# A change to a kernel

A Trainium2 kernel in raw Bass. Each change is traced through the code before it is run; then its result is given, and at the end why.

## The inputs

From the reference program:

~~~python
D_MODEL = 1024
BATCH = 1
SEQ = 512
DEPTH = 1
POOL_WINDOWS = (2, 4, 8, 16)
POOL_GROUPS = len(POOL_WINDOWS)
POOL_WIDTH = D_MODEL
POOL_GROUP = POOL_WIDTH // POOL_GROUPS
SGU_CHUNK = 128
SGU_WIDTH = D_MODEL
SGU_HEADS = 8
SGU_HEAD_DIM = SGU_WIDTH // SGU_HEADS
N_BRANCHES = 2
IN_WIDTH = POOL_WIDTH + 2 * SGU_WIDTH + N_BRANCHES * D_MODEL
D_FF = 2816
CONV_WIDTH = 3
PLE_DIM = 256
EPS = 1e-6
DEPTH_2 = 2
N_MIXERS = 2
A_HEADS = 16
A_KV_HEADS = 2
A_HEAD_DIM = 64
WINDOW = 128
BLOCK = 128
NUM_BUCKETS = 32
MAX_DISTANCE = 128
B_HEADS = 16
Q_LORA = 256
KV_LORA = 128
QK_NOPE = 64
QK_ROPE = 32
V_DIM = 64
ROPE_BASE = 10000.0
NEG = -1e30
N_A_LAYERS = (DEPTH_2 + 1) // 2
N_B_LAYERS = DEPTH_2 // 2
A_IN_COLS = (A_HEADS + 2 * A_KV_HEADS) * A_HEAD_DIM
B_IN_COLS = Q_LORA + KV_LORA + QK_ROPE
_drawn_inputs = setup_inputs
def setup_inputs(seed=0):
    out = dict(first_inputs(seed))
    for name, value in second_inputs(seed + 1).items():
        if name != "x":
            out[name + "_2"] = value
    return out
def setup_inputs(seed=0):
    import zlib
    import numpy as np
    out = dict(_drawn_inputs(seed))
    spreads = {}
    factors = {'sgu_norm': 8.0,
     'b_spatial': 3.188,
     'conv_b': 3.411,
     'ple_norm': 6.614,
     'a_q_gain_2': 6.822,
     'a_k_gain_2': 6.367,
     'a_sinks_2': 3.137,
     'b_q_norm_2': 8.0,
     'b_kv_norm_2': 5.158,
     'b_q_gain_2': 8.0,
     'b_k_gain_2': 7.998}
    for name, (base, spread) in spreads.items():
        noise = np.random.default_rng([zlib.crc32(name.encode()), seed]).standard_normal(out[name].shape)
        drawn = base * np.exp(spread * noise) if base else spread * noise
        out[name] = __import__('jax').numpy.asarray(drawn.astype(out[name].dtype))
    for name, factor in factors.items():
        out[name] = (out[name] * factor).astype(out[name].dtype)
    return out
~~~

## The kernel

This version passes the check below. Parts that the changes do not touch are left out, as marked.

~~~python
import math
from contextlib import ExitStack
import numpy as np
import concourse.bass as bass
from concourse import mybir
F32 = mybir.dt.float32
F32R = mybir.dt.float32r
BF16 = mybir.dt.bfloat16
I32 = mybir.dt.int32
ALU = mybir.AluOpType
ACT = mybir.ActivationFunctionType
AX = mybir.AxisListType
T, D, DFF = 512, 1024, 2816
# ... lines 14 to 27 left out
    def at(self, name):
        if name in self.events:
            return self.events[name]
        assert not self.final, name
        return None, 0
# ... lines 33 to 40 left out
    def up(self, *names, free=None):
        self.n += self.step
        event = (self.sem, self.n)
        if not self.table.final:
            for name in names:
                assert name not in self.table.events, name
                self.table.events[name] = event
            for name in free if isinstance(free, list) else [free] if free else []:
                self.table.vacant.setdefault(name, []).append(event)
        self.table.latest[self.engine] = event
        return self.sem, self.step
# ... lines 52 to 54 left out
    def wait_ge(self, sem, value):
        if value and self.known.get(sem.name, 0) < value:
            self.known[sem.name] = value
            self.e.wait_ge(sem, value)
# ... lines 59 to 63 left out
class Ring:
    def __init__(self, slots, home, before):
        self.slots, self.home, self.before = list(slots), home, before
        self.holder, self.i = [None] * len(slots), -1
    def take(self, name):
        assert name not in self.home, name
        self.i = (self.i + 1) % len(self.slots)
        self.home[name], self.before[name] = self.slots[self.i], self.holder[self.i]
        self.holder[self.i] = name
        return name
    def part(self, k):
        other = Ring(self.slots[-k:], self.home, self.before)
        other.holder = self.holder[-k:]
        self.slots, self.holder, self.i = self.slots[:-k], self.holder[:-k], -1
        return other
    def join(self, other):
        self.slots, self.holder = self.slots + other.slots, self.holder + other.holder
# ... lines 81 to 128 left out
        tiles.append((name, i, square(wi, 8, 256 * i) if name == "aq" else rows4(a["a_w_out_2"][0], i)))
# ... lines 130 to 143 left out
def order(tiles):
    steps, home, before = [], {}, {}
    banks, tmps = Ring(range(8), home, before), Ring(range(3), home, before)
# ... lines 147 to 150 left out
    def do(*step):
        steps.append(step)
# ... lines 153 to 192 left out
    def scale(names):
# ... lines 194 to 215 left out
    def norm_begin(nver, R, steps_at=(0, 1)):
        do("mark", ("norm", nver))
        now["norm"] = nver
        def first():
# ... lines 220 to 228 left out
    def norm_begin_twice(nver, R):
        do("mark", ("norm", nver))
        now["norm"] = nver
        def first():
# ... lines 233 to 246 left out
    def norm_begin_rows(nver):
        do("mark", ("norm", nver))
        now["norm"] = nver
        def first():
# ... lines 251 to 253 left out
    def ffn(tag, kind, nver=None, after=None, after_base=0, mid=None):
# ... lines 255 to 351 left out
    zeds.slots, zeds.holder = zeds.slots + [3], zeds.holder + [None]
# ... lines 353 to 372 left out
    zeds.slots, zeds.holder = zeds.slots[:1], zeds.holder[:1]
    tmps.join(zeds)
    def gate_tile(tag, i, ring=None):
# ... lines 376 to 406 left out
    banks.i = -1
# ... lines 408 to 552 left out
def out_partial(name, src, bases, keys, ring, next_tile, norm_step, add_x, do, after=None, sums=None, late=8):
    units = [(j, c) for j in range(4) for c in range(8)]
    held = {}
    def run(n):
        for j, c in units[:n]:
            base = bases[j % len(bases)]
            if c == 0:
                held[j] = next_tile(name, j, 1)
            b = ring.take((name, j, c))
            do("dense", b, held[j], 0, 2, src, keys(), base, c, None)
            norm_step()
            add_x(c, b, 1.0)
            for x in [c - 1] * (j == 3 and c > 0) + [c] * (j == 3 and c == 7):
                if after:
                    after(x)
                if x < late:
                    sums(x)
            if c == 7:
                do("used", held[j])
        del units[:n]
    return run
def attend_a_order(steps, banks, tmps, next_tile, norm_step, hkeys, pv, xv, h_new, h_pair, stats, add_x, do, dense):
# ... lines 575 to 579 left out
        norm_step()
        tmps.take(("t_akv", half))
        do("a_kv", half)
    do("used", n_kv)
    do("a_k_norm")
# ... lines 585 to 595 stand in the diff
    def q_out(u):
        g, b = u // 4, u % 4
        tmps.take(("t_aq", g, b))
        do("a_q_out", g, b)
    def q_turn(g):
        for hp in range(2):
            banks.take(("a_qt", g, hp))
            do("a_q_turn", g, hp)
    def turns(h):
        slot = 4 + 2 * (h % 2)
        for m in range(2):
            turned.take(("a_t", h, m))
# ... lines 608 to 611 left out
    def values(h):
        slot = 4 + 2 * (h % 2)
        if h % 2 == 0:
            summed.take(("a_o", h // 2))
# ... lines 616 to 620 left out
    for u in range(4):
        q_product(u)
        q_out(u)
    do("a_q_norm", 0)
    q_product(4)
# ... lines 626 to 642 stand in the diff
            do("a_scores", i)
            do("a_soft", i)
            if i + 2 < 16:
# ... lines 646 to 659 stand in the diff
            do("a_exp", i)
            do("a_norm", i)
        if i >= LV and (i - LV) % 2:
            attended((i - LV) // 2)
        if i >= LO:
# ... lines 665 to 671 stand in the diff
    do("b_begin")
    third = tmps.part(2)
    def latent(i, n):
        banks.take(("b_c", i))
        (third if i < 2 else tmps).take(("t_bc", i))
# ... lines 677 to 744 left out
    scored, turned, summed = banks.part(3), banks.part(2), banks.part(1)
# ... lines 746 to 755 left out
        for part in range(3) if i < 16 else ():
# ... lines 757 to 792 left out
    for ring in (scored, turned, summed):
# ... lines 794 to 801 left out
def build(nc, a, out, ctx):
# ... lines 803 to 806 left out
    at, maybe = table.at, table.maybe
# ... lines 808 to 811 left out
    steps, home, before = order(tiles)
    X = sb("X", [128, 8, T])
    Hh, Hl = sb("Hh", [128, 8, T], F32R), sb("Hl", [128, 8, T], F32R)
    Ph, Pl = sb("Ph", [128, 16, T], F32R), sb("Pl", [128, 16, T], F32R)
# ... lines 816 to 837 left out
    gq_a, gk_a, gq_b, gk_b = sm[:, 5:6], sm[:, 6:7], sm[:, 7:8], sm[:, 8:9]
# ... lines 839 to 844 left out
    rs4 = sm[:, 132:136]
# ... lines 846 to 849 left out
    bank_full = signal("pe", "s_bank_full")
    w_hi, pair_hi, act_out = signal("act", "s_w_hi"), signal("act", "s_pair_hi"), signal("act", "s_act_out")
    w_lo, pair_lo, dve_out = signal("dve", "s_w_lo"), signal("dve", "s_pair_lo"), signal("dve", "s_dve_out")
    x_new = signal("dve", "s_x_new")
    w_lo_pool, pool_out = signal("pool", "s_w_lo_pool"), signal("pool", "s_pool_out")
    landed = {n: signal("dma", "d_" + n, 16) for n in (
        "x0", "x1", "par0", "par", "sm", "pos", "pos2", "rb", "ws", "p", "fill", "bw", "out", "bias0", "bias1", "raw0", "raw1")}
    def f(ap):
        return ap.bitcast(F32)
    def bank(name):
        return BANK[home[name]][:, :]
# ... lines 861 to 880 left out
    def mflat(a0, a1):
        return M[:, a0:a1, :].rearrange("p a b -> p (a b)")
# ... lines 883 to 890 left out
    vh, vl = (W[:, 0:8, :].rearrange("p a b -> p (a b)").rearrange("p (n d) -> p n d", n=4) for W in (Ph, Pl))
# ... lines 892 to 895 left out
    BND = [LOWEST] + [float(b) for b in bucket_bounds()]
    GU = 32
    Gv = M[:, 0:4, :].rearrange("p a b -> p (a b)").bitcast(BF16).rearrange("p (q u) -> p q u", q=128)
    acc = Z[:, :].rearrange("p (q u) -> p q u", u=GU)
    steps_h = pki[:, 0:288].bitcast(BF16).rearrange("p (j c) -> p j c", j=3)
# ... lines 901 to 906 stand in the diff
    SEG = [(0, 128), (128, 384), (384, 640), (640, 896)]
    TURNED = [((0, 0), (0, 1), (1, 1), (1, 2)), ((2, 2), (2, 3), (3, 3))]
# ... lines 909 to 915 stand in the diff
    ssq, rq, rms = small[:, 16:32], small[:, 32:48], small[:, 64:80]
    def pflat(W, a, b):
        return W[:, :, :].rearrange("p a b -> p (a b)")[:, a:b]
    kr = krt[:, :].rearrange("p (n d) -> p n d", n=4)
    krot, kr_t0, kr_t1 = (pki[:, 128 * i:128 * i + 128].bitcast(F32).rearrange("p (n d) -> p n d", n=4) for i in range(3))
# ... lines 921 to 925 left out
    qts = [x.rearrange("p (n h d) -> p n h d", n=4, h=2) for x in (mflat(0, 3)[:, 0:768], mflat(0, 3)[:, 768:1536])]
    kts = [x.rearrange("p (n h d) -> p n h d", n=4, h=2) for x in (mflat(3, 6)[:, 0:768], mflat(3, 6)[:, 768:1536])]
    QK = [[(Hh[:, 4 + 2 * x + e, :], Hl[:, 4 + 2 * x + e, :]) for e in range(2)] for x in range(2)]
    PT = [[[pflat(W, 1536 + 1280 * y + z0, 1536 + 1280 * y + z1) for W in (Ph, Pl)]
           for z0, z1 in ((0, 512), (512, 1024), (1024, 1280))] for y in range(2)]
    vB = [[pflat(W, 4096 + 768 * x, 4864 + 768 * x).rearrange("p (n w) -> p n w", n=4) for W in (Ph, Pl)]
          for x in range(4)]
    OB = [(Hh[:, c, :], Hl[:, c, :]) for c in range(4)] + [(Ph[:, q, :], Pl[:, q, :]) for q in (14, 15, 0, 1)]
# ... lines 934 to 953 left out
    def pe_program(pe):
        mm, turn = pe.e.matmul, pe.e.transpose
        def mm3(o, lh, ll, rh, rl, start, stop):
            mm(o, ll, rh, start=start, stop=False)
            mm(o, lh, rl, start=False, stop=False)
            return mm(o, lh, rh, start=False, stop=stop)
# ... lines 960 to 963 left out
        def four(o, src, part=128):
            for n in range(4):
                last = turn(o[0:part, 128 * n:128 * n + 128], src(n), ident[:, :])
            return last
# ... lines 968 to 975 left out
        for kind, *s in steps:
# ... lines 977 to 982 left out
            elif kind == "gains":
# ... lines 984 to 986 left out
                turn(o[:, 0:8], stage[0:8, 0:128], ident[0:8, 0:8]).then_inc(*bank_full.up(("b_gains",)))
            elif kind == "params":
# ... lines 989 to 993 left out
                ins.then_inc(*bank_full.up(("b_par",)))
# ... lines 995 to 1000 left out
            elif kind == "x_in":
# ... lines 1002 to 1005 left out
                four(o, lambda n: xm[:, n, 128 * c:128 * c + 128] if n < 3 else Z[:, 128 * c:128 * c + 128]).then_inc(
                    *bank_full.up(("b_xin", c)))
            elif kind == "dense":
# ... lines 1009 to 1014 left out
                for k in range(K):
                    pe.wait_ge(*at(keys[base + k]))
                    ins = mm3(o, wh[:, k, cc], wl[:, k, cc], xh[:, base + k, :], xl[:, base + k, :], k == 0, k == K - 1)
                    if frees:
                        ins.then_inc(*bank_full.up(("h_read", frees, k), *([b] if k == K - 1 else [])))
                if not frees:
                    ins.then_inc(*bank_full.up(b))
            elif kind == "dense_wide":
# ... lines 1023 to 1026 left out
                for k0, k1 in ((0, K - 2), (K - 2, K)):
                    for c, b in enumerate(names):
# ... lines 1029 to 1034 left out
                        if k1 == K:
                            ins.then_inc(*bank_full.up(b))
            elif kind == "dense_wpool":
# ... lines 1038 to 1045 left out
                ins.then_inc(*bank_full.up(b))
            elif kind in ("norm_cols", "norm_rows"):
# ... lines 1048 to 1052 left out
                ins.then_inc(*bank_full.up(("b_cols", nv)))
            elif kind == "norm2_cols":
# ... lines 1055 to 1062 left out
                ins.then_inc(*bank_full.up(("b_cols", nv)))
            elif kind == "norm_spread":
# ... lines 1065 to 1067 left out
                mm(o, ones[:, :], tmp(("t_diag", nv)), start=True, stop=True).then_inc(
                    *bank_full.up(("b_spread", nv), free=("t_diag", nv)))
            elif kind == "norm2_x":
# ... lines 1071 to 1073 left out
                mm(o, ones[:, :], tmp(("t_diag1", nv)), start=True, stop=True).then_inc(
# ... lines 1075 to 1081 left out
            elif kind == "ws_turn":
                for half in range(2):
# ... lines 1084 to 1087 left out
                    ins.then_inc(*bank_full.up(("b_ws", half)))
            elif kind == "mix":
# ... lines 1090 to 1096 left out
                ins.then_inc(*bank_full.up(("b_mix", h)))
            elif kind == "turn_p":
# ... lines 1099 to 1101 left out
                four(o, lambda n: pm[:, n, 128 * c:128 * c + 128]).then_inc(*bank_full.up(("b_p", c)))
            elif kind == "bias_sum":
# ... lines 1104 to 1107 left out
                for half in range(2):
                    q0 = 64 * half + 16 * v
                    for j in range(3):
                        ins = mm(o, steps_h[:, j, 64 - 64 * half:192 - 64 * half],
                                 Gv[:, q0:q0 + 16, :].rearrange("p q u -> p (q u)"), start=(half, j) == (0, 0),
                                 stop=(half, j) == (1, 2))
                ins.then_inc(*bank_full.up(("b_bias", ch, v)))
            elif kind == "out_tile":
                i, v0, v1 = s
                for c, ver in enumerate((v0, v1)):
                    o = vacant(("b_out", i, c))
                    pe.wait_ge(*at(("x", ver, 2 * i + c)))
                    four(o, lambda n: X[:, 2 * i + c, 128 * n:128 * n + 128]).then_inc(*bank_full.up(("b_out", i, c)))
            elif kind == "a_kv_product":
# ... lines 1122 to 1124 left out
                project(o, weights(n, 0), 0, 256, (2 * half, 2 * half + 1), 256, 8, (Hh, Hl), keys).then_inc(
                    *bank_full.up(("akv", half)))
            elif kind == "a_q":
                g, b, n, keys = s
                o = vacant(("aq", g, b))
                pe.wait_ge(*at(("w_lo", n)))
                project(o, weights(n, 0), 0, 256, (b,), 256, 8, (Hh, Hl), keys).then_inc(*bank_full.up(("aq", g, b)))
            elif kind == "a_k_turn":
                g, = s
                pe.wait_ge(*at("a_kd"))
                o = vacant(("a_kt", g))
                four(o, lambda n: kd[:, n, g, :, :].rearrange("p u d -> p (u d)")).then_inc(*bank_full.up(("a_kt", g)))
            elif kind == "a_q_turn":
# ... lines 1138 to 1149 stand in the diff
                    o = vacant(("a_s", h, m))
# ... lines 1151 to 1157 stand in the diff
                S = SS[h % 3]
                pe.wait_ge(*at(("a_scaled", h)))
                o = vacant(("a_t", h, m))
                for i, (j, n) in enumerate(TURNED[m]):
                    z = SEG[n][0] + 128 * (j - max(n - 1, 0))
                    ins = turn(o[:, 128 * i:128 * i + 128], S[:, z:z + 128], ident[:, :])
                ins.then_inc(*bank_full.up(("a_t", h, m)))
            elif kind == "a_values":
# ... lines 1166 to 1172 left out
                half = slice(0, 128) if odd else slice(64, 192)
                for j in (0, 2, 1, 3):
                    _, m, z, w, q0 = SPAN[j]
                    ins = mm3(o[:, q0:q0 + w], vP[0][:, j, kv, half], vP[1][:, j, kv, half], Ph[:, slot + m, z:z + w],
                              Pl[:, slot + m, z:z + w], not odd and j == 0, bool(odd and j == 3))
                ins.then_inc(*bank_full.up(("a_v", h)))
            elif kind == "b_latent":
# ... lines 1180 to 1183 left out
                cc = slice(0, 128) if i == 2 else slice(128 * i, 128 * i + 128)
# ... lines 1185 to 1187 left out
                ins.then_inc(*bank_full.up(("b_c", i)))
            elif kind == "b_kr":
# ... lines 1190 to 1195 left out
                ins.then_inc(*bank_full.up(("b_kr",)))
            elif kind == "b_sumsq":
# ... lines 1198 to 1206 left out
                ins.then_inc(*bank_full.up(("b_sumsq", e), free=[("t_bc", i) for i in rows]))
            elif kind == "b_kr_turn":
# ... lines 1209 to 1212 left out
                ins.then_inc(*bank_full.up(("b_krt",), free=("t_kr",)))
            elif kind == "b_unit":
# ... lines 1215 to 1224 left out
                ins.then_inc(*bank_full.up(("b_u", g, u)))
            elif kind == "b_qk":
# ... lines 1227 to 1231 left out
                four(o, lambda n: src[x][:, n, hl, :], 96).then_inc(*bank_full.up((name, h)))
            elif kind == "b_scores":
# ... lines 1234 to 1238 left out
                for n, z in PARTS_B[part]:
                    L, qs = 128 * (n + 1), slice(128 * n, 128 * n + 128)
# ... lines 1241 to 1243 left out
                ins.then_inc(*bank_full.up(("b_s", h, part)))
            elif kind == "b_turns":
# ... lines 1246 to 1251 left out
                ins.then_inc(*bank_full.up(("b_t", h, part), free=[("t_e", 2), ("t_e", 3)] if (h, part) == (14, 2) else ()))
            elif kind == "b_values":
# ... lines 1254 to 1268 left out
                ins.then_inc(*bank_full.up(("b_v", h)))
            elif kind == "b_out":
# ... lines 1271 to 1279 left out
                ins.then_inc(*bank_full.up(b))
    def act_program(act):
        run = act.e.activation
# ... lines 1283 to 1289 left out
        for kind, *s in steps:
# ... lines 1291 to 1327 left out
            elif kind == "stats2":
                c, xver = s
                act.wait_ge(*at(("x", xver, c)))
                if c == 0:
                    all_gone("sgu_done")
                    act.wait_ge(*at("pk"))
                    run(SQ2, X[:, c, :], ACT.Square, scale=gain("final_norm", c)).then_inc(
                        *act_out.up(("sq2", 0), ("x_sq2", xver, c)))
                else:
                    run(vacant(("t_sq2", c)), X[:, c, :], ACT.Square, scale=gain("final_norm", c)).then_inc(
                        *act_out.up(("sq2_in", c), ("x_sq2", xver, c)))
            elif kind == "norm_spread":
# ... lines 1340 to 1344 left out
                run(RVIEW[R], bank(("b_spread", nv)), ACT.Copy).then_inc(
                    *act_out.up(("R", nv), free=("b_spread", nv)))
            elif kind == "pool":
# ... lines 1348 to 1350 left out
                run(Ph[:, q, :], tmp(("t_pool", g, c, 0)), ACT.Copy).then_inc(*pair_hi.up(("p_hi", q, s[2])))
            elif kind == "pool_scale":
                b, q, ver = s
                act.wait_ge(*at(b))
                run(Ph[:, q, :], bank(b), ACT.Copy, scale=gain("pool_scale", q - 8)).then_inc(
                    *pair_hi.up(("p_hi", q, ver)))
            elif kind == "pair":
# ... lines 1358 to 1361 left out
                run(Ph[:, q, :], tmp(name) if src == "tmp" else bank(name), ACT.Copy).then_inc(
# ... lines 1363 to 1367 left out
            elif kind == "v":
                n, i, half, _ = s
                act.wait_ge(*at(("v", i, half)))
                act.wait_ge(*at(("rs4", "mix")))
                vv, o = vacant(("t_v", i, half)), bank(("v", i, half))
                for q in range(2):
                    ins = run(vv[:, 256 * q:256 * q + 256], o[:, 256 * q:256 * q + 256], ACT.Gelu,
                              scale=rs4[:, 2 * half + q:2 * half + q + 1])
# ... lines 1376 to 1378 left out
                run(vh[:, 2 * half:2 * half + 2, 256 * i:256 * i + 256], vv.rearrange("p (q d) -> p q d", q=2),
                    ACT.Copy).then_inc(*pair_hi.up(("v_hi", i, half)))
# ... lines 1381 to 1385 left out
            elif kind == "ws_pair":
# ... lines 1387 to 1390 left out
                run(WS[:, 0, :], tmp(("t_ws", h)), ACT.Copy).then_inc(*pair_hi.up(("ws_hi", h)))
            elif kind == "mix":
# ... lines 1393 to 1395 left out
                run(Ph[:, 8 + h, :], tmp(("t_mix", h)), ACT.Copy).then_inc(*pair_hi.up(("p_hi", 8 + h, ver)))
# ... lines 1397 to 1400 left out
            elif kind == "branch_b":
# ... lines 1402 to 1404 left out
                run(Ph[:, c, :], M[:, c, :], ACT.Copy).then_inc(*pair_hi.up(("p_hi", c, ver)))
            elif kind == "bias_sum":
# ... lines 1407 to 1412 left out
                run(Z[:, 512 * v:512 * v + 512], bank(b), ACT.Copy).then_inc(*act_out.up(("bias_part", ch, v), free=b))
# ... lines 1414 to 1417 left out
            elif kind == "conv":
                b, t, cc = s
                act.wait_ge(*at(("scaled", b)))
                run(vacant(t), bank(b), ACT.Identity, bias=convp(-1, cc), scale=convp(2, cc)).then_inc(
# ... lines 1422 to 1426 left out
            elif kind == "ple":
# ... lines 1428 to 1431 left out
                run(M[:, c, :], bank(("ple", c)), ACT.Copy).then_inc(*act_out.up(("ple_m", c), free=("ple", c)))
# ... lines 1433 to 1436 left out
            elif kind == "out_tile":
# ... lines 1438 to 1440 left out
                run(out_m(i)[:, :, 128:256], bank(("b_out", i, 1)).rearrange("p (n d) -> p n d", n=4), ACT.Copy).then_inc(
# ... lines 1442 to 1449 left out
            elif kind == "a_kv":
# ... lines 1451 to 1455 left out
                act.wait_ge(*at(("rs4", "a")))
                for q in range(2):
                    ins = run(sq[:, q], bv[:, q, 0:2, :], ACT.Square, scale=rs4[:, 2 * half + q:2 * half + q + 1])
                ins.then_inc(*act_out.up(("a_ksq", half)))
                for q in range(2):
                    n = 2 * half + q
                    ins = run(vP[0][:, n, :, 64:128], bv[:, q, 2:4, :], ACT.Copy, scale=rs4[:, n:n + 1])
                ins.then_inc(*pair_hi.up(("a_v_hi", half)))
                if half:
                    run(sm[:, 13:14], mhalf, ACT.Exp)
            elif kind == "a_q_out":
                g, b = s
                act.wait_ge(*at(("aq", g, b)))
# ... lines 1469 to 1477 stand in the diff
                act.wait_ge(*at(("a_kt", g)))
                run(Ph[:, g, :], bank(("a_kt", g)), ACT.Copy, scale=gk_a).then_inc(*pair_hi.up(("a_kT_hi", g)))
            elif kind == "a_q_turn":
# ... lines 1481 to 1489 stand in the diff
                nm, sums_, es = (sm[:, 160 + x + 4 * i:164 + x + 4 * i] for i in (1, 2, 3))
                for n, (z0, z1) in enumerate(SEG):
                    if n % 2 == 0:
                        act.wait_ge(*at(("a_biased", h, n // 2)))
                    run(S[:, z0:z1], S[:, z0:z1], ACT.Exp, bias=nm[:, n:n + 1], scale=-1.0, accum_out=sums_[:, n:n + 1])
                run(es, nm, ACT.Exp, bias=sinkc[:, h:h + 1]).then_inc(*act_out.up(("a_exp", h)))
            elif kind == "a_pt":
# ... lines 1497 to 1501 left out
                run(Ph[:, q, 0:w], bank(("a_t", h, m))[:, 0:w], ACT.Copy).then_inc(*pair_hi.up(("a_pt_hi", h, m)))
            elif kind == "b_begin":
                all_gone(("norm", "b"))
            elif kind == "b_latent":
# ... lines 1506 to 1509 left out
                run(Ph[:, i, :], bank(("b_c", i)), ACT.Copy, scale=g).then_inc(*pair_hi.up(("b_cT_hi", i)))
                run(sq, bank(("b_c", i)), ACT.Square).then_inc(*act_out.up(("b_csq", i)))
            elif kind == "b_kr":
                t = vacant(("t_kr",))
                act.wait_ge(*at(("b_kr",)))
                run(t[0:32, :], bank(("b_kr",))[0:32, :], ACT.Copy).then_inc(*act_out.up("b_kr_raw", free=("b_kr",)))
                run(sm[:, 13:14], mhalf, ACT.Exp)
            elif kind == "b_kr_turn":
                act.wait_ge(*at(("b_krt",)))
                act.wait_ge(*at(("rs4", "b")))
# ... lines 1520 to 1522 left out
            elif kind == "b_unit":
# ... lines 1524 to 1528 left out
                if u < 2:
# ... lines 1530 to 1534 left out
                    run(qts[x][:, tb, :, :].rearrange("p n h d -> p n (h d)"), src, ACT.Copy).then_inc(
                        *act_out.up(("b_uqk", g, u), free=("b_u", g, u)))
                else:
# ... lines 1538 to 1542 left out
                    run(kts[x][:, tb, :, 0:64], b4[:, :, :, 0:64], ACT.Copy).then_inc(*act_out.up(("b_uqk", g, u)))
# ... lines 1544 to 1550 left out
                    ins.then_inc(*pair_hi.up(("b_v_hi", g, u)))
            elif kind == "b_qk":
# ... lines 1553 to 1558 left out
                run(QK[h % 2][e][0][0:96, :], bank((name, h))[0:96, :], ACT.Copy, scale=g[0:96, :]).then_inc(
# ... lines 1560 to 1571 left out
            elif kind == "b_pt_hi":
# ... lines 1573 to 1577 left out
                run(PT[h % 2][part][0], bank(("b_t", h, part))[:, 0:w], ACT.Copy).then_inc(
                    *pair_hi.up(("b_pT_hi", h, part)))
            elif kind == "b_attended":
                c, = s
                act.wait_ge(*at(("b_v", 2 * c + 1)))
                run(OB[c][0], bank(("b_o", c)), ACT.Copy).then_inc(*pair_hi.up(("hb_hi", c)))
    def dve_program(dve):
        tt, ts, stt, copy, reduce = (dve.e.tensor_tensor, dve.e.tensor_scalar, dve.e.scalar_tensor_tensor,
# ... lines 1586 to 1594 left out
        def rsqrt(dst, src, n, name, free=None):
# ... lines 1596 to 1601 left out
        def root(dst, name):
# ... lines 1603 to 1609 left out
            for i in range(3):
# ... lines 1611 to 1613 left out
                stt(u, u, -0.5, v, ALU.mult, ALU.mult).then_inc(*dve_out.up((name, i, "vy2")))
                dve.wait_ge(*at((name, i, "vy2")))
                stt(dst, u, 1.5, dst, ALU.add, ALU.mult).then_inc(*dve_out.up(name if i == 2 else (name, i + 1)))
# ... lines 1617 to 1621 left out
        def low_of(name, q, ver, src, hi, free):
            dve.wait_ge(*at(hi))
            tt(Pl[:, q, :], src, f(Ph[:, q, :]), ALU.subtract).then_inc(*pair_lo.up(("p", q, ver), free=free))
        for kind, *s in steps:
            if kind == "mark":
                table.alias((s[0], "dve"), "dve")
            elif kind == "split":
                n, low = s
# ... lines 1630 to 1835 left out
            elif kind == "conv":
# ... lines 1837 to 1839 left out
                stt(v[:, 1:T], o[:, 0:T - 1], convp(1, cc), v[:, 1:T], ALU.mult, ALU.add).then_inc(
                    *dve_out.up(("conv1", t)))
                dve.wait_ge(*at(("conv1", t)))
                stt(v[:, 2:T], o[:, 0:T - 2], convp(0, cc), v[:, 2:T], ALU.mult, ALU.add).then_inc(
# ... lines 1844 to 1849 left out
            elif kind == "add_x":
# ... lines 1851 to 1855 left out
                stt(X[:, c, :], bank(b), factor, X[:, c, :], ALU.mult, ALU.add).then_inc(*x_new.up(("x", ver, c), free=b))
# ... lines 1857 to 1876 left out
            elif kind == "trig":
# ... lines 1878 to 1898 left out
                stt(r, kk, -c1, ang, ALU.mult, ALU.add).then_inc(*dve_out.up("rest1"))
                dve.wait_ge(*at("rest1"))
                stt(r, kk, -c2, r, ALU.mult, ALU.add).then_inc(*dve_out.up("rest2"))
                dve.wait_ge(*at("rest2"))
                stt(r, kk, -c3, r, ALU.mult, ALU.add).then_inc(*dve_out.up("rest3"))
# ... lines 1904 to 1928 left out
            elif kind == "a_kv":
# ... lines 1930 to 1936 left out
                for q in range(2):
                    n = 2 * half + q
                    ins = stt(vP[1][:, n, :, 64:128], bv[:, q, 2:4, :], rs4[:, n:n + 1], f(vP[0][:, n, :, 64:128]),
                              ALU.mult, ALU.subtract)
                ins.then_inc(*pair_lo.up(("a_v_lo", half)))
            elif kind == "a_k_norm":
# ... lines 1943 to 1945 left out
                tt(rk4, rk4, rs4.unsqueeze(2).broadcast_to([128, 4, 2]), ALU.mult).then_inc(*dve_out.up("a_rk"))
                dve.wait_ge(*at("a_rk"))
                for half in range(2):
                    bv = bank(("akv", half)).rearrange("p (n g d) -> p n g d", n=2, g=4)
                    for u in range(2):
                        ins = tt(kd[:, 2 * half:2 * half + 2, :, u, :], bv[:, :, 0:2, :],
                                 rk4[:, 2 * half:2 * half + 2, :].unsqueeze(3).broadcast_to([128, 2, 2, 64]), ALU.mult)
# ... lines 1953 to 1956 left out
                if g and b == 0:
                    dve.wait_ge(*at(("a_qss_in", g - 1)))
                reduce(ssq[:, 4 * b:4 * b + 4], tmp(("t_aq", g, b))[:, 0:256].rearrange("p (m d) -> p m d", d=64), AX.X,
                       ALU.add).then_inc(*dve_out.up(("a_qss", g, b), free=("t_aq", g, b)))
            elif kind == "a_q_norm":
# ... lines 1962 to 1981 stand in the diff
                nm = sm[:, 164 + x:168 + x]
                dve.wait_ge(*at("a_sinks"))
                for m in range(2):
                    o = bank(("a_s", h, m))
                    dve.wait_ge(*at(("a_s", h, m)))
                    dve.wait_ge(*at(("bias", h)))
                    if h > 1:
                        dve.wait_ge(*at(("a_t", h - 3, 1) if h > 2 else ("a_kt", 1)))
# ... lines 1990 to 1994 left out
                    ins.then_inc(*dve_out.up(("a_biased", h, m), free=("a_s", h, m)))
# ... lines 1996 to 2003 left out
            elif kind == "a_pt":
# ... lines 2005 to 2007 left out
                tt(Pl[:, q, 0:w], bank(("a_t", h, m))[:, 0:w], f(Ph[:, q, 0:w]), ALU.subtract).then_inc(
                    *pair_lo.up(("p", q, ver), free=("a_t", h, m)))
            elif kind == "b_begin":
                all_gone(("norm", "b"))
            elif kind == "b_latent":
# ... lines 2013 to 2016 left out
                stt(Pl[:, i, :], bank(("b_c", i)), g, f(Ph[:, i, :]), ALU.mult, ALU.subtract).then_inc(
# ... lines 2018 to 2033 left out
            elif kind == "b_factors":
# ... lines 2035 to 2040 left out
                if e:
                    dve.wait_ge(*at(("rs4", "b")))
                    tt(rs4sq, rs4, rs4, ALU.mult).then_inc(*dve_out.up("b_rs4sq"))
# ... lines 2044 to 2054 left out
                tt(lat[:, cols], lat[:, cols], rs4, ALU.mult).then_inc(*dve_out.up(("b_lat", e)))
# ... lines 2056 to 2061 left out
            elif kind == "b_unit":
# ... lines 2063 to 2071 left out
                if u > 1:
# ... lines 2073 to 2078 left out
                    ins.then_inc(*pair_lo.up(("b_v_lo", g, u), free=("b_u", g, u)))
            elif kind == "b_qk":
# ... lines 2081 to 2084 left out
                stt(lo_[0:96, :], bank((name, h))[0:96, :], g[0:96, :], f(hi[0:96, :]), ALU.mult, ALU.subtract).then_inc(
# ... lines 2086 to 2104 left out
            elif kind == "b_pt_lo":
# ... lines 2106 to 2109 left out
                tt(lo_, bank(("b_t", h, part))[:, 0:w], f(hi), ALU.subtract).then_inc(
# ... lines 2111 to 2116 left out
            elif kind == "b_attended":
                c, = s
                dve.wait_ge(*at(("hb_hi", c)))
                tt(OB[c][1], bank(("b_o", c)), f(OB[c][0]), ALU.subtract).then_inc(
                    *pair_lo.up(("hb", c), free=("b_o", c)))
    def pool_program(pool):
        memset, select, tt = pool.e.memset, pool.e.affine_select, pool.e.tensor_tensor
        for kind, *s in steps:
            if kind == "mark":
                table.alias((s[0], "pool"), "pool")
            elif kind == "consts":
                memset(ident[:, :], 0.0).then_inc(*pool_out.up("ident0"))
# ... lines 2129 to 2136 left out
                select(out=ident[:, :], in_=ident[:, :], compare_op=ALU.not_equal, fill=1.0, base=0, pattern=[[-1, 128]],
                       channel_multiplier=1).then_inc(*pool_out.up("ident"))
                memset(maskb[:, :], 0.0).then_inc(*pool_out.up("maskb0"))
# ... lines 2140 to 2145 left out
                memset(TMP[:, :, 0:16], 0.0).then_inc(*pool_out.up("const"))
            elif kind == "split":
                n, low = s
                if low == "pool":
                    for i, (x, y) in enumerate(halves(n)):
# ... lines 2151 to 2153 left out
                        tt(Wl[:, n % 3, x:y], RAW[:, n % 2, x:y], f(Wh[:, n % 3, x:y]), ALU.subtract).then_inc(
                            *w_lo_pool.up(*([("w_lo", n)] if i else [])))
            elif kind == "stats":
                nv, c, _ = s
                if c and nv != "mix":
                    pool.wait_ge(*at(("sq_in", nv, c)))
                    pool.wait_ge(*at(("sq", nv, c - 1)))
                    tt(SQ, SQ, tmp(("t_sq", nv, c)), ALU.add).then_inc(
                        *pool_out.up(("sq", nv, c), free=("t_sq", nv, c)))
            elif kind == "stats2":
                c, _ = s
                if c:
                    pool.wait_ge(*at(("sq2_in", c)))
                    pool.wait_ge(*at(("sq2", c - 1)))
                    tt(SQ2, SQ2, tmp(("t_sq2", c)), ALU.add).then_inc(*pool_out.up(("sq2", c), free=("t_sq2", c)))
            elif kind == "v_norm":
                pool.wait_ge(*at("ws_landed"))
                select(out=wsp, in_=wsp, compare_op=ALU.is_ge, fill=0.0, base=0, pattern=[[0, 8], [-1, 128]],
                       channel_multiplier=1).then_inc(*pool_out.up("ws_masked"))
            elif kind == "bias_consts":
                for event in gone("sgu_done"):
                    pool.wait_ge(*event)
                rows_ = Z[:, 0:128].rearrange("p (n k) -> p n k", n=4)
                for k in range(32):
                    ins = memset(rows_[:, :, k:k + 1], BND[k])
                ins.then_inc(*pool_out.up("bounds"))
                memset(rb2[:, 16:32], 0.0).then_inc(*pool_out.up("rb_zero"))
# ... lines 2181 to 2186 stand in the diff
                ins.then_inc(*pool_out.up("a_pad"))
            elif kind == "a_q_norm":
                g, = s
                pool.wait_ge(*at(("a_qss", g, 3)))
                if g:
                    pool.wait_ge(*at(("a_rq", g - 1)))
                tt(rms, ssq, eps64.broadcast_to([128, 16]), ALU.add).then_inc(*pool_out.up(("a_qss_in", g)))
                pool.wait_ge(*at(("a_qss_in", g)))
# ... lines 2195 to 2200 stand in the diff
                rs = sm[:, 168 + x:172 + x]
                pool.wait_ge(*at(("a_rsum", h)))
                tt(S[:, 0:128], S[:, 0:128], rs[:, 0:1].broadcast_to([128, 128]), ALU.mult)
                v = S[:, 128:896].rearrange("p (n s) -> p n s", n=3)
                tt(v, v, rs[:, 1:4].unsqueeze(2).broadcast_to([128, 3, 256]), ALU.mult).then_inc(
                    *pool_out.up(("a_scaled", h)))
            elif kind == "b_begin":
                for event in gone(("norm", "b")):
                    pool.wait_ge(*event)
                for x in range(4):
                    for W in vB[x]:
                        ins = memset(f(W[:, :, 64:128]), 0.0)
                ins.then_inc(*pool_out.up("b_pad"))
            elif kind == "b_rotate":
# ... lines 2215 to 2218 left out
                c_, s_ = (table_of(0, i).unsqueeze(2).broadcast_to([128, 4, 2, 32]) for i in range(2))
# ... lines 2220 to 2226 left out
                tt(t2, q[:, :, :, 64:80], s_[:, :, :, 16:32], ALU.mult).then_inc(
                    *pool_out.up(("b_rot_products", g)))
                pool.wait_ge(*at(("b_rot_products", g)))
                tt(q[:, :, :, 64:80], t0[:, :, :, 0:16], t1, ALU.add)
                tt(q[:, :, :, 80:96], t0[:, :, :, 16:32], t2, ALU.add).then_inc(*pool_out.up(("b_rot", g)))
            elif kind == "b_norm":
# ... lines 2233 to 2244 left out
                tt(v, ss[g % 2][:, c0:c1], v_scale[:, c0:c1], ALU.mult).then_inc(*pool_out.up(("b_y", g, c0, "scaled")))
                pool.wait_ge(*at(("b_y", g, c0, "scaled")))
                tt(v, v, v_shift[:, c0:c1], ALU.add).then_inc(*pool_out.up(("b_y", g, c0, "mean")))
                pool.wait_ge(*at(("b_y", g, c0, "mean")))
                tt(y, v, mhalf.broadcast_to([128, c1 - c0]), ALU.pow).then_inc(*pool_out.up(("b_y", g, c0)))
# ... lines 2250 to 2252 left out
            elif kind == "b_scale":
# ... lines 2254 to 2265 left out
                tt(kf[:, :, 0:64], kf[:, :, 0:64], fk.unsqueeze(2).broadcast_to([128, 8, 64]), ALU.mult).then_inc(
                    *pool_out.up(("b_ks", g)))
            elif kind == "b_sum":
# ... lines 2269 to 2273 left out
                ins.then_inc(*pool_out.up(("b_scaled", h)))
    def out_m(i):
        return M[:, 2 * i:2 * i + 2, :].rearrange("p a b -> p (a b)").rearrange("p (n d) -> p n d", n=4)
    def sp_program(sp):
        dma = sp.e.dma_start
        pos = flat(a["positions_2"])
        for kind, *s in steps:
# ... lines 2281 to 2303 left out
            elif kind == "small_loads":
# ... lines 2305 to 2310 left out
                dma(sinkc, a["a_sinks_2"].broadcast_to([128, 16])).then_inc(*landed["sm"].up())
# ... lines 2312 to 2315 left out
                for i, (name, d, row) in enumerate((("b_q_gain_2", gq_b, grow_q), ("b_k_gain_2", gk_b, grow_k))):
                    dma(d[0:64, :], flat(a[name]).rearrange("(n o) -> n o", o=1)[0:64, :]).then_inc(*landed["sm"].up())
                    dma(row, a[name][:, 64:96].broadcast_to([128, 32])).then_inc(
# ... lines 2319 to 2327 left out
            elif kind == "bias_consts":
# ... lines 2329 to 2335 left out
                for n in range(4):
                    dma(pki[32 * n:32 * n + 32, 0:255], PS[1 + 128 * n:256 + 128 * n].rearrange(
                        "(o n) -> o n", o=1).broadcast_to([32, 255])).then_inc(*landed["pos2"].up())
                    dma(pki[32 * n:32 * n + 32, 256:384], PS[128 + 128 * n:256 + 128 * n].rearrange(
                        "(o n) -> o n", o=1).broadcast_to([32, 128])).then_inc(
# ... lines 2341 to 2405 left out
~~~

## The check

Each version is built for the chip and then run in the instruction-level simulator with its race detector on. The run must end, and the outputs must be finite and agree with the reference within bounds. A version can fail by a data race, a semaphore race, a deadlock, NaN or inf, wrong values, a read of memory that it has not written, or a refusal by the build. The simulator fills memory that was never written with NaN and refuses most reads of bytes that still belong to an earlier tile.

## Change 1, to the kernel above

~~~diff
--- before.py
+++ after.py
@@ -585,11 +585,11 @@
     do("a_bias", 0)
     do("a_bias", 1)
     tile, products = {}, []
-    def q_product(u):
+    def q_product(u, ring=None):
         g, b = u // 4, u % 4
         if b == 0:
             tile[g] = next_tile("aq", g, 1)
-        (products[0] if products else banks).take(("aq", g, b))
+        (ring or (products[0] if products else banks)).take(("aq", g, b))
         do("a_q", g, b, tile[g], hkeys())
         if b == 3:
             do("used", tile[g])
@@ -626,17 +626,24 @@
     for g in range(2):
         banks.take(("a_kt", g))
         do("a_k_turn", g)
+    do("a_k_low", 0)
+    turned = banks.part(2)
     products.append(banks.part(1))
     q_product(5)
+    banks.i = banks.holder.index(("a_kt", 1))
     q_turn(0)
+    do("a_k_low", 1)
     q_out(4)
-    scored, turned, summed = banks.part(2), banks.part(2), banks.part(1)
+    q_product(6, turned)
+    scored, summed = banks.part(2), banks.part(1)
     LT, LV, LO = 2, 3, 7
     out_units = out_partial("ao", "P", [8, 10], lambda: [("p", q, pv[q]) for q in range(16)], banks, next_tile,
                             norm_step, add_x, do, lambda c: h_pair(c, "ffn_norm2_2", 0), lambda c: stats(c, "s1"))
     for i in range(16 + LV):
-        if i < 11 and i % 4 < 3:
-            q_out(5 + i)
+        for u in {0: (5,), 1: (6, 7), 2: ()}.get(i, (5 + i,) if i < 11 else ()):
+            q_out(u)
+        if i == 11:
+            banks.join(products[0])
         if i < 16:
             for m in range(2):
                 scored.take(("a_s", i, m))
@@ -646,14 +653,12 @@
                 do("a_bias", i + 2)
         if 0 <= i - LT < 16:
             turns(i - LT)
-        if i % 4 == 2 and i < 11:
+        if i in (1, 6, 10):
             do("a_q_norm", i // 4 + 1)
         if i % 4 == 3 and i < 15:
             q_turn(i // 4 + 1)
-        if i < 11 and i % 4 == 3:
-            q_out(5 + i)
-        if i < 10:
-            q_product(6 + i)
+        if i < 10 and i != 1:
+            q_product(7 if i == 0 else 6 + i)
         if i >= LV:
             values(i - LV)
         if i < 16:
@@ -665,7 +670,7 @@
             out_units(2)
         if i == 11:
             h_new("s1")
-    for ring in (scored, turned, summed, products[0]):
+    for ring in (scored, turned, summed):
         banks.join(ring)
     out_units(32)
 def attend_b_order(banks, tmps, next_tile, norm_step, hkeys, h_new, h_pair, stats, add_x, do):
@@ -901,6 +906,7 @@
     step_of = pki[:, 288:296].bitcast(BF16)
     own_rows = pki[:, 304:308].bitcast(F32)
     qt = mflat(0, 2).rearrange("p (n d) -> p n d", n=4)
+    QB = [qt[:, n, :] for n in range(4)] + [mflat(2, 8)[:, 2688:2944]]
     SS = [mflat(2, 8)[:, 896 * i:896 * i + 896] for i in range(3)]
     kd = mflat(6, 8).rearrange("p (n g u d) -> p n g u d", n=4, g=2, u=2)
     BR = [Z[:, 1024 * i:1024 * i + 896] for i in range(2)]
@@ -909,7 +915,8 @@
     SPAN = [(0, 0, 0, 256, 0), (1, 0, 256, 256, 128), (2, 1, 0, 256, 256), (3, 1, 256, 128, 384)]
     vP = [W[:, 13:16, :].rearrange("p a b -> p (a b)").rearrange("p (n g w) -> p n g w", n=4, g=2) for W in (Ph, Pl)]
     QT = [(Ph[:, 3, :], Pl[:, 3, :]), (WS[:, 0, :], WS[:, 1, :]), (Ph[:, 12, :], Pl[:, 12, :]),
-          (Ph[:, 2, :], Pl[:, 2, :])]
+          ]
+    KB = (Ph[:, 2, :], Pl[:, 2, :])
     nsink = small[:, 48:64]
     ssk, rk = small[:, 0:8], small[:, 8:16]
     rk4 = rk.rearrange("p (n g) -> p n g", n=4)
@@ -1138,12 +1145,11 @@
                 g, hp = s
                 pe.wait_ge(*at(("a_qn", g)))
                 o = vacant(("a_qt", g, hp))
-                four(o, lambda n: qt[:, n, 128 * hp:128 * hp + 128]).then_inc(*bank_full.up(("a_qt", g, hp)))
+                four(o, lambda n: QB[(4 * g + n) % 5][:, 128 * hp:128 * hp + 128]).then_inc(*bank_full.up(("a_qt", g, hp)))
             elif kind == "a_scores":
                 h, = s
-                part = slice(64 * (h % 2), 64 * (h % 2) + 64)
-                qh, ql = QT[h // 2 % 4]
-                kh, kl = Ph[:, h // 8, :], Pl[:, h // 8, :]
+                q = QT[h // 2 % 3][h % 2]
+                kh, kl = Ph[:, h // 8, :], KB[h // 8] if h % 2 else Pl[:, h // 8, :]
                 pe.wait_ge(*at(("a_qT", h // 2)))
                 pe.wait_ge(*at(("a_kT", h // 8)))
                 for m in range(2):
@@ -1151,7 +1157,8 @@
                     for n in (2 * m, 2 * m + 1):
                         qs, ks = slice(128 * n, 128 * n + 128), slice(128 * max(n - 1, 0), 128 * (n + 1))
                         s0, s1 = (z - SEG[2 * m][0] for z in SEG[n])
-                        ins = mm3(o[:, s0:s1], qh[part, qs], ql[part, qs], kh[part, ks], kl[part, ks], True, True)
+                        mm(o[:, s0:s1], q[:, qs], kl[:, ks], start=True, stop=False)
+                        ins = mm(o[:, s0:s1], q[:, qs], kh[:, ks], start=False, stop=True)
                     ins.then_inc(*bank_full.up(("a_s", h, m)))
             elif kind == "a_turns":
                 h, m = s
@@ -1469,9 +1476,12 @@
                 o = bank(("aq", g, b))[:, 0:256]
                 sq = vacant(("t_aq", g, b))[:, 0:256]
                 run(sq, o, ACT.Square, scale=rs4[:, b:b + 1]).then_inc(*act_out.up(("a_qsq", g, b)))
-                if g:
-                    act.wait_ge(*at(("a_qt", g - 1, 1)))
-                run(qt[:, b, :], o, ACT.Copy, scale=rs4[:, b:b + 1]).then_inc(
+                u = 4 * g + b
+                if u == 4:
+                    act.wait_ge(*at(("a_kt", 1)))
+                if u > 4:
+                    act.wait_ge(*at(("a_qt", (u - 5) // 4, 1)))
+                run(QB[u % 5], o, ACT.Copy, scale=rs4[:, b:b + 1]).then_inc(
                     *act_out.up(("a_q", g, b), free=("aq", g, b)))
             elif kind == "a_k_turn":
                 g, = s
@@ -1481,9 +1491,11 @@
                 g, hp = s
                 c = 2 * g + hp
                 act.wait_ge(*at(("a_qt", g, hp)))
-                if c > 3:
-                    act.wait_ge(*at(("a_s", 2 * c - 7, 1)))
-                run(QT[c % 4][0], bank(("a_qt", g, hp)), ACT.Copy, scale=gq_a).then_inc(*pair_hi.up(("a_qT_hi", c)))
+                if c > 2:
+                    act.wait_ge(*at(("a_s", 2 * c - 5, 1)))
+                for x, part in enumerate((slice(0, 64), slice(64, 128))):
+                    ins = run(QT[c % 3][x][part, :], bank(("a_qt", g, hp))[part, :], ACT.Copy, scale=gq_a[part, :])
+                ins.then_inc(*pair_hi.up(("a_qT_hi", c)))
             elif kind == "a_exp":
                 h, = s
                 S, x = SS[h % 3], 16 * (h % 4)
@@ -1962,20 +1974,31 @@
                 g, = s
                 dve.wait_ge(*at(("a_rq", g)))
                 dve.wait_ge(*at(("a_q", g, 3)))
-                qv = qt.rearrange("p n (m d) -> p (n m) d", d=64)
-                tt(qv, qv, rq.unsqueeze(2).broadcast_to([128, 16, 64]), ALU.mult).then_inc(*dve_out.up(("a_qn", g)))
-            elif kind == "a_k_turn":
+                for b0, b1 in ((0, 4),) if g == 0 else ((0, g - 1), (g - 1, g), (g, 4)):
+                    if b0 == b1:
+                        continue
+                    first = (4 * g + b0) % 5
+                    qv = QB[4] if first == 4 else qt[:, first:first + b1 - b0, :].rearrange("p n d -> p (n d)")
+                    qv = qv.rearrange("p (m d) -> p m d", d=64)
+                    ins = tt(qv, qv, rq[:, 4 * b0:4 * b1].unsqueeze(2).broadcast_to([128, 4 * (b1 - b0), 64]), ALU.mult)
+                ins.then_inc(*dve_out.up(("a_qn", g)))
+            elif kind == "a_k_low":
                 g, = s
                 dve.wait_ge(*at(("a_kT_hi", g)))
-                stt(Pl[:, g, :], bank(("a_kt", g)), gk_a, f(Ph[:, g, :]), ALU.mult, ALU.subtract).then_inc(
-                    *pair_lo.up(("a_kT", g), free=("a_kt", g)))
+                dve.wait_ge(*at("a_zero"))
+                for W, part in ((Pl[:, g, :], slice(0, 64)), (KB[g], slice(64, 128))):
+                    ins = stt(W[part, :], bank(("a_kt", g))[part, :], gk_a[part, :], f(Ph[part, g, :]), ALU.mult,
+                              ALU.subtract)
+                ins.then_inc(*pair_lo.up(("a_kT", g), free=("a_kt", g)))
             elif kind == "a_q_turn":
                 g, hp = s
                 c = 2 * g + hp
-                qh, ql = QT[c % 4]
+                low, high = slice(0, 64), slice(64, 128)
                 dve.wait_ge(*at(("a_qT_hi", c)))
-                stt(ql, bank(("a_qt", g, hp)), gq_a, f(qh), ALU.mult, ALU.subtract).then_inc(
-                    *pair_lo.up(("a_qT", c), free=("a_qt", g, hp)))
+                for q, part, other in zip(QT[c % 3], (low, high), (high, low)):
+                    ins = stt(q[other, :], bank(("a_qt", g, hp))[part, :], gq_a[part, :], f(q[part, :]), ALU.mult,
+                              ALU.subtract)
+                ins.then_inc(*pair_lo.up(("a_qT", c), free=("a_qt", g, hp)))
             elif kind == "a_soft":
                 h, = s
                 S, B, x = SS[h % 3], BR[h % 2], 16 * (h % 4)
@@ -2181,6 +2204,8 @@
             elif kind == "a_begin":
                 for event in gone(("norm", "a")):
                     pool.wait_ge(*event)
+                memset(f(Pl[:, 0:3, :]), 0.0)
+                memset(f(KB[0]), 0.0).then_inc(*pool_out.up("a_zero"))
                 for W in vP:
                     memset(f(W[:, :, :, 0:64]), 0.0)
                     ins = memset(f(W[:, :, :, 128:192]), 0.0)
@@ -2195,6 +2220,7 @@
                 if g:
                     pool.wait_ge(*at(("a_qn", g - 1)))
                 tt(rq, rms, mhalf.broadcast_to([128, 16]), ALU.pow).then_inc(*pool_out.up(("a_rq", g)))
+                pool.wait_ge(*at(("a_qn", g)))
             elif kind == "a_norm":
                 h, = s
                 S, x = SS[h % 3], 16 * (h % 4)
~~~

### Trace

1. The hunks in order.
 - `q_product` gains a `ring` argument.
 - The pre-loop part takes `turned` early, adds `a_k_low` steps, sets `banks.i`, and puts product 6 in `turned`.
 - The loop reschedules `q_out`, `q_product` and `a_q_norm`, and joins the product bank at i = 11.
 - The final join loses `products[0]`.
 - `QB` has five 256-column query slots. `QT` drops to three pairs, and `KB` takes Ph/Pl column 2.
 - PE `a_q_turn` reads `QB`. `a_scores` does two full-height matmuls instead of `mm3` over 64 rows.
 - ACT `a_q_out` waits differently. ACT `a_q_turn` writes two halves.
 - DVE normalises in pieces, `a_k_low` replaces its `a_k_turn`, and `a_q_turn` writes crossed halves.
 - Pool zeroes Pl 0..2 and Ph 2, and waits for `a_qn` at the end of `a_q_norm`.

2. Score algebra. `kd` carries each key twice (`u`), so `Ph[:, g, :]` holds k_hi in both halves. For even h, `QT[..][0]` holds q_hi in rows 0-63 and q_lo in 64-127. Times `kh` this gives q_hi·k_hi + q_lo·k_hi. `Pl[:, g]` has k_lo below and zero above, giving q_hi·k_lo. For odd h, `QT[..][1]` has q_hi in 64-127 and q_lo in 0-63, and `KB[g]` has k_lo in 64-127 with zero below. These are the same three terms as `mm3`. The conditional in `kh, kl = ...` binds only to the second element, which is intended.

3. Accumulation bits. Each segment does start=True, then start=False at once. The second segment's start clears bits over the whole bank, but the first segment is already complete and its data stays. The values hold.

4. Who writes every byte PE reads? ACT writes `[x][part]` for x = 0 (0-63) and x = 1 (64-127). DVE writes `q[other]`, so 64-127 of x = 0 and 0-63 of x = 1. All four halves are covered. Keys: Pl 0..2 and Ph 2 are zeroed, then `a_k_low` fills rows 0-63 of Pl g and 64-127 of KB[g], after `dve.wait_ge(*at("a_zero"))`. The two memsets share Pool's queue and the increment sits on the second; Pl 2 is `KB[1]`, in the first memset. Are Pool cores an issue? Each core serves its own partitions of both memsets, and the second instruction's completion needs every core, each having finished its share of the first.

5. Operand legality. The `stt` inputs `bank[part]`, `gq_a[part]`, `f(q[part])` share a start quadrant; only the output starts elsewhere. Only one tensor input is in PSUM and one in SBUF, so the Trainium skill's hang with two SBUF inputs in different quadrants does not arise. The output in another quadrant than the last output only makes the instruction held. Both starts are 0 or 64.

6. Reuse of `QT`. Pair c replaces c-3, last read by head 2(c-3)+1 = 2c-5. The line `act.wait_ge(*at(("a_s", 2 * c - 5, 1)))` names it. c = 3 waits head 1 (turned at i = 3); c = 4 waits head 3; c = 7 waits head 9 (turned at i = 11). All those scores are already in PE's stream. DVE follows through `a_qT_hi`.

7. `QB` space. `mflat(2, 8)` has 3072 columns, and `SS` ends at 2688. Slot 4 takes 2688:2944, inside `kd` (columns 2048 to 3072). Does u = 4 overwrite keys still being turned? `if u == 4: act.wait_ge(*at(("a_kt", 1)))` closes it, since both turns are on PE in order.

8. `QB` reuse. Slot u%5 was last held by u-5, group (u-5)//4. u = 5 waits a_qt(0,1); u = 8 (slot 3, holder 3) waits group 0; u = 9 waits group 1; u = 13 waits group 2, turned at i = 7, and `q_out(13)` is at i = 8. u = 12 at i = 7 needs only group 1. No cycle.

9. DVE pieces.
 - g = 1: (0,1) slot 4; (1,4) slots 0..2.
 - g = 2: (0,1) slot 3; (1,2) slot 4; (2,4) slots 0,1.
 - g = 3: (0,2) slots 2,3; (2,3) slot 4; (3,4) slot 0.

 None crosses the end of `qt`, and `rq[:, 4*b0:4*b1]` matches each. PE reads `QB[(4*g+n)%5]`, the same map.

10. Schedule. Outs: 5 at i = 0; 6, 7 at i = 1; then 8..15 at i = 3..10. Products: 7 at i = 0, 8..15 at i = 2..9. The single product bank has 7 after out 5, 8 after out 7, 9 after out 8, and 15 after out 14. Norms at i = 1, 6, 10 follow outs 7, 11, 15. Turns at 3, 7, 11 precede heads 4, 8, 12. `ssq` is rewritten at b = 0 after `a_qss_in(g-1)`; outs 8 and 12 follow norms 1 and 2.

11. Bank rings before the loop. Call the 8-list position of a_kt(1) p; then a_kt(0) is at p-1 and aq4 at p-2. DVE frees a_kt(1) only after its `a_q_turn` 0, and ACT frees aq4 only after its turn 0. Could `q_turn(0)` take either? `banks.i = banks.holder.index(("a_kt", 1))` starts just after p in a five-slot ring, so p+1 and p+2 are taken. For p = 4 that is 0,1 with aq4 at 2; for p = 2 it is 3,4 with aq4 at 0; for p = 0 it is 1,2 with aq4 at 6, in `turned`. `q_product(5)` uses slot 5, which is aq4's only if p = 7, where `index` would raise anyway. p itself depends on left-out takes; p of 5, 6 or 7 would be an exception, and the printed lines do not decide it.

12. `q_product(6, turned)` comes after `q_out(4)`, so even aq4's bank frees in time. a_t(0,1) at i = 2 reuses its slot after out 6 at i = 1. Ring sizes sum 2+1+2+1+2 = 8. Joining the product bank at i = 11 leaves aq15, freed at i = 10, as holder; it is not joined twice.

13. Does Pool's new wait for `a_qn(g)` close a cycle? DVE needs a_rq(g), already raised, and a_q(g,3), earlier in ACT's stream than the exps of that i. Pool's pending `a_norm` work comes later and gates none of these.

14. The new Pool memsets of P columns 0..2 follow `for event in gone(("norm", "a")): pool.wait_ge(*event)`. Whether every earlier read of those columns precedes the mark is in left-out lines; the same waits already protect columns 13..15.

15. Weighing. No fault follows from the printed lines. The riskiest new access is slot 4 laid over `kd`, closed by the `a_kt` wait; next is a_kt(1)'s bank with its late release, kept out of `q_turn(0)` by the `banks.i` line. Residual doubt lies in the ring position and the reach of the norm mark. The forecast is a pass.

Verdict before the run: it passes the check (chance of passing: 77 in 100).

### Result

The version passed the check. It also gave the right result on a Trainium2 chip.

## Why change 1 passed

A near version deadlocked:

~~~text
DeadlockException: Deadlock detected!
simulate(): machine quiescent with 63 timeline(s) still parked — deadlock:
  core 0 I-15209: parked on SemWait { wait: SyncWait { sync_type: semaphore, id: 100, ant_name: Some("s_bank_full"), wait_mode: sem_ge_imm, wait_value: Some(290), wait_reg: None }, receive_overhead_ns: 8 }
  core 0 I-18842: parked on SemWait { wait: SyncWait { sync_type: semaphore, id: 102, ant_name: Some("s_pair_hi"), wait_mode: sem_ge_imm, wait_value: Some(139), wait_reg: None }, receive_overhead_ns: 7 }
[cut]
~~~

From that version to this one:

~~~diff
--- before.py
+++ after.py
@@ -631,4 +631,5 @@
     products.append(banks.part(1))
     q_product(5)
+    banks.i = banks.holder.index(("a_kt", 1))
     q_turn(0)
     do("a_k_low", 1)
~~~

The easiest place to break is the bank choice for `q_turn(0)`. After the two `part` calls `banks` has five slots and `self.i` is -1, so the takes would be slots 0 and 1. Two recent banks free too late. `("aq", 1, 0)` (product 4) is freed by ACT in `q_out(4)`, issued after ACT's `a_q_turn`. `("a_kt", 1)` is freed by DVE in `a_k_low` 1, issued after DVE's `a_q_turn`. If PE's `vacant(("a_qt", g, hp))` waits for either, ACT waits for that PE result and DVE waits for `a_qT_hi`: a cycle. `banks.i = banks.holder.index(("a_kt", 1))` makes the takes the two slots after that bank, missing both.

The near version lacks only this line. Its parked waits on `s_bank_full` 290 and `s_pair_hi` 139 are likely ACT's and DVE's waits in `a_q_turn`; the message names neither. The rule comes from the code: a release must not stand behind a wait on the taker in its own engine's queue.

The trace in hindsight. The forecast was right. Step 11 decided it: it names both late releases and shows that the line steers `q_turn(0)` past them. Step 11 left p, the slot of `("a_kt", 1)`, open; the build settles that p is within 0 to 4, and the near deadlock excludes 4, where the line would change nothing. Step 14 rested on left-out lines about the norm mark; the simulator run reported no race there.

To carry over. When a ring of banks is split and its cursor falls back to -1, list the last holders in the remaining slots and check that each one's release comes before the next taker in the queue of the engine that frees it.
